# A change to a kernel

A Trainium2 kernel in raw Bass. Each change is traced through the code before it is run; then its result is given, and at the end why.

## The inputs

From the reference program:

~~~python
D_MODEL = 1024
BATCH = 1
SEQ = 1024
DEPTH = 1
DEC_BATCH = 8
DEC_SEQ = 8
PAST_LEN = 8192
PAGE_SIZE = 128
H_A = 4
DK_A = D_MODEL // 16
DV_A = D_MODEL // 8
GATE_RANK = 16
GATE_NORM = 16.0
H_B = 4
DK_B = D_MODEL // 8
DV_B = D_MODEL // 8
D_FF = -(-8 * D_MODEL // (3 * 256)) * 256
CHUNK = 32
EPS = 1e-6
SPLIT_SIZES = (H_A * DK_A, H_A * DK_A, H_A * DV_A, H_A * DV_A, GATE_RANK,
               H_B * DK_B, H_B * DK_B, H_B * DV_B, H_B * DV_B)
D_IN = sum(SPLIT_SIZES)
kernel_name = "hymba_gla_hgrn2_step"
_drawn_inputs = setup_inputs
def setup_inputs(seed: int = 0) -> dict:
    key = jax.random.key(seed)
    ks = jax.random.split(key, 20)
    f32 = jnp.float32
    nrm = lambda k, shape, s: jax.random.normal(k, shape, f32) * s
    return {
        "x_prompt": nrm(ks[0], (BATCH, SEQ, D_MODEL), 1.0),
        "x_sample": nrm(ks[1], (DEC_BATCH, DEC_SEQ, D_MODEL), 1.0),
        "state_gla": nrm(ks[2], (DEPTH, DEC_BATCH, H_A, DK_A, DV_A), 2.0),
        "state_hgrn": nrm(ks[3], (DEPTH, DEC_BATCH, H_B, DK_B, DV_B), 0.5),
        "norm_mix": 1.0 + nrm(ks[4], (DEPTH, D_MODEL), 0.02),
        "w_in": nrm(ks[5], (DEPTH, D_MODEL, D_IN), D_MODEL ** -0.5),
        "w_a2": nrm(ks[6], (DEPTH, GATE_RANK, H_A * DK_A), GATE_RANK ** -0.5),
        "b_a": nrm(ks[7], (DEPTH, H_A * DK_A), 0.01),
        "lb_param": nrm(ks[8], (DEPTH + 1, H_B * DK_B), 1.0),
        "onorm_a": 1.0 + nrm(ks[9], (DEPTH, DV_A), 0.02),
        "onorm_b": 1.0 + nrm(ks[10], (DEPTH, DV_B), 0.02),
        "w_o": nrm(ks[11], (DEPTH, D_MODEL, D_MODEL), D_MODEL ** -0.5),
        "norm_ffn": 1.0 + nrm(ks[12], (DEPTH, D_MODEL), 0.02),
        "w1": nrm(ks[13], (DEPTH, D_MODEL, D_FF), D_MODEL ** -0.5),
        "w3": nrm(ks[14], (DEPTH, D_MODEL, D_FF), D_MODEL ** -0.5),
        "w2": nrm(ks[15], (DEPTH, D_FF, D_MODEL), D_FF ** -0.5),
        "norm_final": 1.0 + nrm(ks[16], (D_MODEL,), 0.02),
    }
def setup_inputs(seed=0):
    import zlib
    import numpy as np
    out = dict(_drawn_inputs(seed))
    spreads = {}
    factors = {'b_a': 8.0, 'onorm_a': 6.138, 'onorm_b': 6.118, 'norm_ffn': 4.385, 'norm_final': 2.863}
    for name, (base, spread) in spreads.items():
        noise = np.random.default_rng([zlib.crc32(name.encode()), seed]).standard_normal(out[name].shape)
        drawn = base * np.exp(spread * noise) if base else spread * noise
        out[name] = __import__('jax').numpy.asarray(drawn.astype(out[name].dtype))
    for name, factor in factors.items():
        out[name] = (out[name] * factor).astype(out[name].dtype)
    return out
~~~

## The kernel

This version passes the check below. Parts that the changes do not touch are left out, as marked.

~~~python
from contextlib import ExitStack
import concourse.bass as bass
from concourse import mybir
F32 = mybir.dt.float32
F32R = mybir.dt.float32r
U32 = mybir.dt.uint32
ACT = mybir.ActivationFunctionType
ALU = mybir.AluOpType
P = 128
D = 1024
KT_D = D // P
SEQ = 1024
HALF = 512
SB, ST = 8, 8
NS = SB * ST
NTOK = SEQ + NS
HA, KA = 4, 64
HB = 4
NH = HA + HB
NH_0 = NH - 2
V = 128
RANK = 16
RANK2 = 2 * RANK
SLOTS = HA // 2 + HB
DFF = 2816
GROUPS = DFF // 256
CH = 32
SC = 128
# ... lines 29 to 34 left out
L_SIZE = KT_D * RANK2
# ... lines 36 to 38 left out
HALF_UNITS = O0_UNIT + O_UNITS
F0_UNIT = 2 * HALF_UNITS
A_TILES = 2 * (A_UNITS + G_UNITS)
QT, KTL, GT = 0, SLOTS, 2 * SLOTS
FT = KTL + HA // 2
# ... lines 44 to 50 left out
V_GMIX, V_GFFN, V_BA, V_LB, V_ONA, V_ONB, V_ALL = 0, 8, 16, 18, 26, 27, 28
PLACE = [4, 5, 6, 7, 0, 1, 2, 3, 8]
FF_CHUNKS = [(0, 384), (384, 384), (768, 320)]
# ... lines 54 to 61 stand in the diff
S_ORDER = [4, 5, 2, 3, 0, 1]
S_PLACES = [[0, 2, 1, 3], [4, 5, 6, 7]]
G_COLS = [[(0, 256), (256, 256 + NS)], [(0, HALF)]]
G_PIECES = [[(2, 4, 2, 2), (0, 3, 2, 4), (0, 3, 2, 4), (0, 3, 1, 0)],
# ... lines 66 to 68 left out
def g_pieces(h, c, at):
    done = sum(sum(G_PIECES[h][m]) for m in range(c)) + sum(G_PIECES[h][c][:at])
    return range(done, done + G_PIECES[h][c][at])
def g_piece(h, n):
    part = n % 2
    q = n // 2 % len(G_COLS[h])
    g, ft = divmod(n // 2 // len(G_COLS[h]), 2)
# ... lines 76 to 81 left out
def o_place(h, r, t):
    if t == 4:
        return (0, 1)[r % 2], 0
    banks = [(4, 5), (1, 6), (5, 2), (1, 0)][r] if h == 0 else [(4, 5), (6, 7)][r % 2]
# ... lines 86 to 92 left out
def build(nc, x_prompt, x_sample, state_gla, state_hgrn, wstream_a, wstream_l, wstream_b, wstream_f,
          consts, pvec, w_a2, norm_final,
          y_prompt, y_sample, new_gla_p, new_hgrn_p, new_gla_s, new_hgrn_s):
    with ExitStack() as ctx:
        def sem(name):
            return ctx.enter_context(nc.semaphore(name))
        def tensor(scope, name, shape, dt=F32):
# ... lines 100 to 108 stand in the diff
        ms = small[:, 0:9]
        ms2 = small[:, 87:88]
# ... lines 111 to 120 left out
        p_main = tensor(mix, "p_main", [P, NSC, A_TILES, SC])
# ... lines 122 to 124 left out
        val = tensor(mix, "val", [P, 5, NH * V])
# ... lines 126 to 130 left out
        h_hi = tensor(hscope, "h_hi", [P, KT_D, HALF + NS], F32R)
        h_lo = tensor(hscope, "h_lo", [P, KT_D, HALF + NS], F32R)
# ... lines 133 to 143 left out
        xscope = ExitStack()
        tensor(xscope, "p_main_place", [P, NSC * A_TILES * SC + 2 * NH * NS])
# ... lines 146 to 163 stand in the diff
        lr_t = [x_res[0:RANK2, 6, 0:HALF + NS], val[0:RANK2, 4, 0:HALF]]
        az_s = x_res[:, 7, 0:2 * NS].rearrange("p (a t) -> p a t", a=2)
        az_m = att[:].rearrange("p g n t -> p (g n t)").rearrange("p (c a t) -> p c a t", c=NSC, a=2)
        s_state = x_res[:, 0:SLOTS, :].rearrange("p s (b v) -> p s b v", b=SB)
# ... lines 168 to 176 left out
        k_place = [p_main[:, c, KTL + 2:KTL + 6, :] for c in range(NSC)]
# ... lines 178 to 183 stand in the diff
        m32 = con[:, C_M32:C_M32 + SLOTS * SC]
        m8 = p_samp[:, GT:GT + SLOTS, :].rearrange("p a t -> p (a t)")
        smask = con[0:NS, C_SMASK:C_SMASK + NS].bitcast(U32)
        bmask = con[0:NS, C_BMASK:C_BMASK + SB]
# ... lines 188 to 197 left out
        half_done = sem("weights_hi_first_half")
# ... lines 199 to 205 stand in the diff
        lb_e, lb_v = sem("lb_exp"), sem("lb_vector")
        eps_set = sem("eps_set")
        sq_done, lnms_done = sem("squares_done"), sem("ln_mean_done")
        rs_done, xn_done = sem("rstd_done"), sem("xn_done")
        tr_done, th_done, tl_done = sem("transposed"), sem("turned_hi"), sem("turned_lo")
        hi_done, lo_done, used = sem("weights_hi"), sem("weights_lo"), sem("unit_used")
# ... lines 212 to 242 left out
        ms_dve = sem("last_squares_added")
        oe_dve = sem("output_pairs_added")
# ... lines 245 to 250 stand in the diff
        block = ctx.enter_context(nc.Block())
# ... lines 252 to 254 left out
        def _(sp):
            def load_pair(p):
                for t in (2 * p, 2 * p + 1):
                    sp.dma_start(x_res[:, PLACE[t], :], x_prompt[t * P:(t + 1) * P, :]).then_inc(
                        x_ld[p] if t else x0_ld, 16)
            load_pair(0)
            sp.dma_start(con[:, 0:C_M32], consts[:, 0:C_M32]).then_inc(id_ld, 16)
            sp.dma_start(raw0[:], wstream_a[0]).then_inc(raw0_ld, 16)
            sp.dma_start(pv[:], pvec).then_inc(pv_ld, 16)
            load_pair(1)
            sp.dma_start(x_res[0:NS, 8, :], x_sample).then_inc(x_ld[2], 16)
# ... lines 266 to 351 left out
                    load_o(u0, 3)
# ... lines 353 to 366 stand in the diff
                    sp.dma_start(y_sample, x_res[0:NS, 8, :]).then_inc(out_st, 16)
                elif n < 8:
                    sp.dma_start(y_prompt[t * P:(t + 1) * P, :], x_res[:, PLACE[t], :]).then_inc(out_st, 16)
                else:
                    for q in range(2):
                        sp.wait_ge(yf_done, n + 1 + q)
                        cols = slice(512 * q, 512 * (q + 1))
                        sp.dma_start(y_prompt[t * P:(t + 1) * P, cols], x_res[:, PLACE[t], cols]).then_inc(out_st, 16)
            sp.wait_ge(out_st, 2 * 16 * NH + 16 * 10)
        def act_copies_before(u):
            h, r = divmod(u, HALF_UNITS)
            return G0_UNIT * h + min(r, G0_UNIT)
        def slot_of(u):
            return u % 2 if u < F0_UNIT else (u - F0_UNIT) % 3
# ... lines 381 to 386 stand in the diff
            nc.gpsimd.memset(fac[:], 1.0).then_inc(ones_fac, 1)
            nc.gpsimd.memset(state[:], 0.0).then_inc(zero_state, 1)
            for h in range(2):
                pool.wait_ge(lo_done, HALF_UNITS * h + L_UNIT + 1)
                s = slot_of(HALF_UNITS * h + L_UNIT)
                hi, lo = (w[s][:, 0:L_SIZE].rearrange("p (k n) -> p k n", k=KT_D)[:, :, RANK:RANK2]
                          for w in (whi, wlo))
                nc.gpsimd.tensor_copy(hi, lo).then_inc(paired, 1)
                pool.wait_ge(ev_v, HALF_UNITS * h + L_UNIT + 3)
                pool.wait_ge(ev_a, 2 + act_copies_before(HALF_UNITS * h + L_UNIT))
                parts = [p_main[:, :, 0:2, :]] + ([p_samp[:, 0:2, :]] if h == 0 else [])
# ... lines 398 to 450 left out
                if h == 0:
                    pool.wait_ge(s_on, 1)
# ... lines 453 to 478 stand in the diff
            main, samp = stage_parts(n)[:2]
            first = main[0][0]
# ... lines 481 to 484 left out
        def first_tiles(group):
            main, samp = stage_parts(0)[:2]
            return (main + [samp])[2 * group:2 * group + 2]
        def sum_place(C, g, samp=False):
# ... lines 489 to 495 left out
        def turns_in(h, r):
            return [k for part in turns_at(h, r) for k in (part if r >= 2 else [part])]
        def s_tiles(g, first=0):
# ... lines 499 to 504 stand in the diff
        def _(act):
            act.preload_act_table_set("natural_log_exp_and_others")
            def split_hi(u):
# ... lines 508 to 510 left out
                else:
                    act.wait_ge(raw0_ld, 16 * max(u, 1))
                if u >= 2:
                    act.wait_ge(used, u - 1)
                s = slot_of(u)
                first = 0
                if u in IN_HALVES:
                    first = 1024
                    nc.scalar.activation(whi[s][:, 0:first], raw_of(u)[:, 0:first], ACT.Copy).then_inc(half_done, 1)
# ... lines 520 to 588 left out
            def fold(scratch):
                nc.scalar.activation(scratch, x_res[NS:P, 8, :], ACT.Copy).then_inc(fold_act, 1)
# ... lines 591 to 662 left out
            for h in range(2):
# ... lines 664 to 827 left out
                if h == 0:
# ... lines 829 to 841 left out
                    nc.scalar.activation(pr_att[:, :, 0, :], s_gate, ACT.Copy).then_inc(oh_act, 1)
                else:
                    squares(2)
                    for r in range(O_UNITS):
                        if r:
                            split_hi(u0 + O0_UNIT + r + 1)
                        for k in turns_in(1, r):
# ... lines 849 to 870 stand in the diff
            squares(3)
# ... lines 872 to 907 stand in the diff
        @block.vector
        def _(dve):
            def split_lo(u):
# ... lines 911 to 913 left out
                if u in IN_HALVES:
                    first = 1024
                    dve.wait_ge(half_done, IN_HALVES.index(u) + 1)
                    nc.vector.tensor_tensor(wlo[s][:, 0:first], raw_of(u)[:, 0:first],
                                            whi[s][:, 0:first].bitcast(F32), ALU.subtract)
                dve.wait_ge(hi_done, u + 1)
                nc.vector.tensor_tensor(wlo[s][:, first:size], raw_of(u)[:, first:size],
                                        whi[s][:, first:size].bitcast(F32), ALU.subtract).then_inc(lo_done, 1)
# ... lines 922 to 957 left out
            def fold(count, scratch):
                dve.wait_ge(fold_act, count)
                nc.vector.tensor_tensor(x_res[0:NS, 8, :], x_res[0:NS, 8, :], scratch, ALU.add).then_inc(fold_dve, 1)
# ... lines 961 to 1077 left out
            for h in range(2):
# ... lines 1079 to 1293 left out
                if h == 0:
# ... lines 1295 to 1331 left out
                    nc.vector.tensor_tensor(pr_att[:, :, 1, :], s_gate, pr_att[:, :, 0, :].bitcast(F32),
                                            ALU.subtract).then_inc(ol_dve, 1)
                else:
                    for r in range(O_UNITS):
# ... lines 1336 to 1342 left out
                        dve.wait_ge(used, u + 1)
# ... lines 1344 to 1346 left out
            def lo_of(slot, raw, count):
# ... lines 1348 to 1374 stand in the diff
                dve.wait_ge(rsf, n + 1)
                for a, b in ([(0, D)] if n < 8 else [(0, 512), (512, D)]):
# ... lines 1377 to 1410 stand in the diff
            scale(3)
            scale(3, 1)
# ... lines 1413 to 1426 stand in the diff
                nc.tensor.matmul(out, a_hi, b_hi, start=first, stop=False)
                nc.tensor.matmul(out, a_hi, b_lo, start=False, stop=False)
                return nc.tensor.matmul(out, a_lo, b_hi, start=False, stop=last)
            def both(out, a, b_hi, b_lo, first, last):
                nc.tensor.matmul(out, a, b_hi, start=first, stop=False)
                return nc.tensor.matmul(out, a, b_lo, start=False, stop=last)
            def first_turn(p, kk):
                pe.wait_ge(xn_done, 2 * p + 2)
# ... lines 1435 to 1464 left out
            for h in range(2):
# ... lines 1466 to 1845 left out
                else:
# ... lines 1847 to 1857 left out
                    for r in range(2, O_UNITS):
                        o_tile(r, 4)
                        for t in range(4):
                            o_tile(r, t)
                            for k in turns_at(1, r)[t]:
# ... lines 1863 to 1877 stand in the diff
                a, b = slice(ft * P, (ft + 1) * P), slice(col, col + w)
                for k in range(first, end):
                    last = three(ps[:, 2 * (st % 2) + 1, 0:w], w3_hi[:, k, a], w3_lo[:, k, a],
                                 f_hi[:, k, b], f_lo[:, k, b], k == 0, k == KT_D - 1)
                if end == KT_D:
# ... lines 1883 to 1910 stand in the diff
            w1_step(0)
            w1_step(1)
            pe.wait_ge(lo_done, F0_UNIT + 2)
            pe.wait_ge(ev_v, F0_UNIT + 2)
# ... lines 1915 to 1918 left out
            for k in range(4, KT_D + 1):
# ... lines 1920 to 1934 stand in the diff
    w_in = f["w_in"][0]
# ... lines 1936 to 1940 left out
    def unit(w, rows, first, cols):
        part = w[:, first:first + cols]
# ... lines 1943 to 1953 left out
    wstream_f = np.stack([part for i in range(GROUPS) for part in (
        unit(w1, D, 256 * i, 256), unit(w3, D, 256 * i, 256), unit(w2[256 * i:256 * (i + 1)], 256, 0, D))])
# ... lines 1956 to 1994 left out
~~~

## The check

Each version is built for the chip and then run in the instruction-level simulator with its race detector on. The run must end, and the outputs must be finite and agree with the reference within bounds. A version can fail by a data race, a semaphore race, a deadlock, NaN or inf, wrong values, a read of memory that it has not written, or a refusal by the build. The simulator fills memory that was never written with NaN and refuses most reads of bytes that still belong to an earlier tile.

## Change 1, to the kernel above

~~~diff
--- before.py
+++ after.py
@@ -54,8 +54,16 @@
 def half_tiles(h):
     tiles = [(PLACE[4 * h + j], P, j * P) for j in range(4)]
     return tiles + [(8, NS, HALF)] if h == 0 else tiles
-OUT_TILES = [0, 1, 2, 3, 4, 5, 8, 6, 7]
-FINAL_TILES = [0, 1, 2, 3, 4, 5, 6, 8, 7]
+FINAL_TILES = [3, 0, 4, 1, 5, 2, 8, 7, 6]
+PAIRS = [(0, 3), (1, 4), (2, 5), (6, 7)]
+A11, A12, S3, A22, S1, S2, S4 = range(7)
+B11, B21, B22, T1, T2, T3, T4 = range(7)
+A21 = S1
+PRODUCTS = [(A11, B11), (S1, T1), (S3, T3), (S2, T2), (A12, B21), (A22, T4), (S4, B22)]
+ADDED = [(0, 0, 0), (1, 1, 0), (2, 0, 1), (4, 0, 0), (5, 1, 0), (6, 0, 1)]
+PAIR_PE, PAIR_DVE, PAIR_ACT = 7, 6, 4
+Y_PE, Y_DVE, Y_ACT = 4 * PAIR_PE + 2, 4 * PAIR_DVE + 2, 4 * PAIR_ACT
+MAIN, REST = slice(0, 384), slice(384, 512)
 ORDER = [0, 2, 4, 5, 1, 3, 6, 7]
 A_PLACES = [(g, at, ORDER[4 * g + at]) for at in (0, 1) for g in (0, 1)]
 B_PLACES = [(g, at, ORDER[4 * g + at]) for g in (0, 1) for at in (2, 3)]
@@ -100,9 +108,13 @@
             return scope.enter_context(nc.sbuf_tensor(name, shape, dt))
         con = tensor(ctx, "con", [P, C_ALL])
         pv = tensor(ctx, "pv", [P, V_ALL])
+        with ExitStack() as later:
+            g_sum = tensor(later, "g_sum", [P, 2, NS], F32R)
         wa2 = tensor(ctx, "wa2", [RANK2, HA * KA])
         x_res = tensor(ctx, "x_res", [P, 9, D])
         raw0 = tensor(ctx, "raw0", [P, 2048])
+        with ExitStack() as scratch:
+            w_all = tensor(scratch, "w_all", [P, 2048])
         whi = [tensor(ctx, f"whi{s}", [P, 2048], F32R) for s in range(2)]
         wlo = [tensor(ctx, f"wlo{s}", [P, 2048], F32R) for s in range(2)]
         small = tensor(ctx, "small", [P, 88])
@@ -146,18 +158,20 @@
         f_xn = tensor(xscope, "f_xn", [P, 3, D])
         xscope.close()
         ffn = ExitStack()
-        raw1 = tensor(ffn, "raw1", [P, 2048])
         yscope = ExitStack()
+        raw1 = tensor(yscope, "raw1", [P, 2048])
         f_xn3 = tensor(yscope, "f_xn3", [P, 4, D])
         yscope.close()
-        whi.append(tensor(ffn, "whi2", [P, 2048], F32R))
-        wlo.append(tensor(ffn, "wlo2", [P, 2048], F32R))
-        gated = tensor(ffn, "gated", [P, 2, 384])
-        nf = tensor(ffn, "nf", [P, D])
-        g_hi = tensor(ffn, "g_hi", [P, 2, SEQ], F32R)
-        g_lo = tensor(ffn, "g_lo", [P, 2, SEQ], F32R)
+        w2_hi = tensor(ffn, "w2_hi", [P, 7, 512], F32R)
+        with ExitStack() as sums:
+            w2_all = tensor(sums, "w2_all", [P, 7, 512])
+        w2_lo = tensor(ffn, "w2_lo", [P, 7, 512], F32R)
+        g_hi = tensor(ffn, "g_hi", [P, 7, 512], F32R)
+        with ExitStack() as sums:
+            g_all = tensor(sums, "g_all", [P, 7, 512])
+        g_lo = tensor(ffn, "g_lo", [P, 7, 512], F32R)
         g_samp = tensor(ffn, "g_samp", [P, 2, 2, NS], F32R)
-        tensor(ffn, "f_gap", [P, 2384])
+        tensor(ffn, "f_gap", [P, 80])
         f_hi = tensor(ffn, "f_hi", [P, KT_D, NTOK], F32R)
         f_lo = tensor(ffn, "f_lo", [P, KT_D, NTOK], F32R)
         ffn.close()
@@ -178,6 +192,11 @@
         s_att = k_place[0].rearrange("p a t -> p (a t)").rearrange("p (n t) -> p n t", n=NH)
         ps = ctx.enter_context(nc.psum_tensor("ps", [P, 8, 512], F32))
         raw_one = p_main[:, NSC - 1].rearrange("p a t -> p (a t)")[:, 0:2048]
+        y_copy = con[:, 0:1024].rearrange("p (s t) -> p s t", s=2)
+        s_all = con[:, 1024:1024 + 3 * NS].rearrange("p (k t) -> p k t", k=3)
+        nf = raw0[:, 0:D]
+        y_junk = raw0[:, D:2 * D]
+        y_fold = w_all[0:NS, 0:D]
         ident = con[:, C_ID:C_ID + P]
         ones = con[:, C_ONE:C_ONE + P]
         causal = con[:, C_CAUSAL:C_CAUSAL + P].bitcast(U32)
@@ -199,7 +218,7 @@
         one_ld = sem("unit_1_loaded")
         paired = sem("low_rank_parts_paired")
         xr_ld = sem("x_reloaded")
-        raw0_ld, raw1_ld = sem("raw0_loaded"), sem("raw1_loaded")
+        raw0_ld = sem("raw0_loaded")
         st_ld = sem("sample_states_loaded")
         nf_ld = sem("norm_final_loaded")
         out_st = sem("outputs_stored")
@@ -245,6 +264,11 @@
         fold_act, fold_dve = sem("sample_upper_copied"), sem("sample_folded")
         step_pe, silu_f, gm_done, gh_done, gl_done = (
             sem("ffn_step_done"), sem("ffn_silu"), sem("ffn_gated"), sem("ffn_g_hi"), sem("ffn_g_lo"))
+        gc_done, gsh_done, gs_done = sem("ffn_g_sums"), sem("ffn_sample_hi"), sem("ffn_sample_lo")
+        w1_used, t_done = sem("ffn_w1_used"), sem("ffn_w2_sums")
+        gss_done = sem("ffn_sample_sum")
+        xt_done, y_act, y_pool = sem("residuals_changed"), sem("ffn_out_copied"), sem("ffn_out_c22")
+        post_pool, post_dve = sem("outputs_changed_back"), sem("last_outputs_changed_back")
         y_pe, y_dve = sem("ffn_out_done"), sem("ffn_out_added")
         sqf, lnf, rsf, yf_done = (
             sem("final_squares"), sem("final_ln_mean"), sem("final_rstd"), sem("final_y"))
@@ -353,14 +377,13 @@
             for part in range(3):
                 sp.wait_ge(lo_done, F0_UNIT + part)
                 sp.dma_start(raw0[:], wstream_f[part]).then_inc(raw0_ld, 16)
-            sp.wait_ge(used, F0_UNIT)
-            sp.dma_start(nf[:], norm_final.partition_broadcast(P)).then_inc(nf_ld, 16)
             with sp.Fori(1, GROUPS) as i:
-                sp.wait_ge(lo_done, i * 3 + F0_UNIT)
-                sp.dma_start(raw0[:], wstream_f[bass.ds(i * 3, 1)].rearrange("u p c -> p (u c)")).then_inc(raw0_ld, 16)
-                sp.dma_start(raw1[:], wstream_f[bass.ds(i * 3 + 1, 1)].rearrange("u p c -> p (u c)")).then_inc(raw1_ld, 16)
-                sp.wait_ge(lo_done, i * 3 + F0_UNIT + 1)
-                sp.dma_start(raw0[:], wstream_f[bass.ds(i * 3 + 2, 1)].rearrange("u p c -> p (u c)")).then_inc(raw0_ld, 16)
+                for part in range(3):
+                    sp.wait_ge(lo_done, i * 3 + (F0_UNIT + part))
+                    sp.dma_start(raw0[:], wstream_f[bass.ds(i * 3 + part, 1)].rearrange("u p c -> p (u c)")
+                                 ).then_inc(raw0_ld, 16)
+            sp.wait_ge(lo_done, GROUPS * 3 + F0_UNIT)
+            sp.dma_start(nf, norm_final.partition_broadcast(P)).then_inc(nf_ld, 16)
             for n, t in enumerate(FINAL_TILES):
                 sp.wait_ge(yf_done, n + 1)
                 if t == 8:
@@ -381,6 +404,26 @@
         IN_HALVES = [0, V0_UNIT, HALF_UNITS + V0_UNIT]
         def raw_of(u):
             return raw_one if u == 1 else raw0
+        def wide(ap):
+            return ap.rearrange("p (a d) -> p a d", a=2)
+        def stage_parts(n):
+            hole = p_main[:, 0:2, KTL + 2:KTL + 6, :].rearrange("p c a t -> p c (a t)")
+            first = PLACE[4 * (n % 2)]
+            scratch = {0: [wide(val[:, j, :]) for j in range(4)],
+                       1: [wide(val[:, j, :]) for j in range(4)],
+                       2: [wide(f_xn[:, j, :]) for j in range(3)] + [hole],
+                       3: [wide(f_xn3[:, j, :]) for j in range(4)]}[n]
+            main = [(first + j, P, scratch[j] if n == 1 else wide(x_res[:, first + j, :]), scratch[j])
+                    for j in range(4)]
+            s_scratch = {0: wide(val[0:NS, 4, :]), 3: wide(raw1[0:NS, 0:D])}.get(n)
+            samp = (8, NS, wide(x_res[0:NS, 8, :]), s_scratch) if s_scratch is not None else None
+            hi, lo = (h_hi, h_lo) if n < 2 else (f_hi, f_lo)
+            return main, samp, hi, lo, HALF if n == 3 else 0, HALF if n == 0 else SEQ, V_GMIX if n < 2 else V_GFFN
+        N_STAGES = 4
+        def turn_bank(n, k):
+            return [1, (6, 4)[k % 2], (2, 3)[k % 2], 4 + k % 4][n]
+        def tiles_before(n):
+            return sum(len(stage_parts(m)[0]) + bool(stage_parts(m)[1]) for m in range(n))
         @block.gpsimd
         def _(pool):
             nc.gpsimd.memset(eps_t, EPS).then_inc(eps_set, 1)
@@ -453,26 +496,37 @@
                     pool.wait_ge(sg_dve, 1)
                     nc.gpsimd.tensor_tensor(s_gate, p_samp[:, 0:NH, :],
                                             p_samp[:, GT:GT + NH, :], ALU.mult).then_inc(s_og, 1)
-        def wide(ap):
-            return ap.rearrange("p (a d) -> p a d", a=2)
-        def stage_parts(n):
-            hole = p_main[:, 0:2, KTL + 2:KTL + 6, :].rearrange("p c a t -> p c (a t)")
-            first = PLACE[4 * (n % 2)]
-            scratch = {0: [wide(val[:, j, :]) for j in range(4)],
-                       1: [wide(val[:, j, :]) for j in range(4)],
-                       2: [wide(f_xn[:, j, :]) for j in range(3)] + [hole],
-                       3: [wide(f_xn3[:, j, :]) for j in range(4)]}[n]
-            main = [(first + j, P, scratch[j] if n == 1 else wide(x_res[:, first + j, :]), scratch[j])
-                    for j in range(4)]
-            s_scratch = {0: wide(val[0:NS, 4, :]), 3: wide(raw1[0:NS, 0:D])}.get(n)
-            samp = (8, NS, wide(x_res[0:NS, 8, :]), s_scratch) if s_scratch is not None else None
-            hi, lo = (h_hi, h_lo) if n < 2 else (f_hi, f_lo)
-            return main, samp, hi, lo, HALF if n == 3 else 0, HALF if n == 0 else SEQ, V_GMIX if n < 2 else V_GFFN
-        N_STAGES = 4
-        def turn_bank(n, k):
-            return [1, (6, 4)[k % 2], (2, 3)[k % 2], 4 + k % 4][n]
-        def tiles_before(n):
-            return sum(len(stage_parts(m)[0]) + bool(stage_parts(m)[1]) for m in range(n))
+            pairs = [[x_res[:, PLACE[t], :] for t in pair] for pair in PAIRS]
+            pool.wait_ge(xn_done, tiles_before(N_STAGES))
+            for x1, x2 in pairs:
+                nc.gpsimd.tensor_tensor(x2[:, 0:512], x2[:, 512:D], x2[:, 0:512], ALU.subtract).then_inc(xt_done, 1)
+                nc.gpsimd.tensor_tensor(x1[:, 512:D], x2[:, 512:D], x1[:, 512:D], ALU.subtract).then_inc(xt_done, 1)
+            def add_copies(i, p, at, first=False):
+                x = pairs[p][1][:, 512:D]
+                for m in range(4):
+                    pool.wait_ge(y_act, i * Y_ACT + (at + m + 1))
+                    if not (first and m == 0):
+                        pool.wait_ge(y_pool, i * Y_ACT + (at + m))
+                    nc.gpsimd.tensor_tensor(x, y_copy[:, m % 2, :], x, ALU.add).then_inc(y_pool, 1)
+            def change_back(p):
+                x1, x2 = pairs[p]
+                end = GROUPS - 1
+                pool.wait_ge(y_pool, end * Y_ACT + (p + 1) * PAIR_ACT)
+                for m, x in enumerate((x2[:, 0:512], x1[:, 512:D])):
+                    pool.wait_ge(y_dve, end * Y_DVE + p * PAIR_DVE + 5 + m)
+                    nc.gpsimd.tensor_tensor(x, x2[:, 512:D], x, ALU.subtract).then_inc(post_pool, 1)
+            def group(i, last=False, first=False):
+                if not first:
+                    add_copies(i, 3, 3 * PAIR_ACT - Y_ACT)
+                for p in range(3):
+                    add_copies(i, p, p * PAIR_ACT, first and p == 0)
+                    if last:
+                        change_back(p)
+            group(0, first=True)
+            with pool.Fori(1, GROUPS - 1) as i:
+                group(i)
+            group(GROUPS - 1, last=True)
+            add_copies(GROUPS - 1, 3, 3 * PAIR_ACT)
         def turns_before(n):
             return sum(KT_D * bool(stage_parts(m)[0]) + bool(stage_parts(m)[1]) for m in range(n))
         def row_groups(n):
@@ -499,6 +553,9 @@
             return p_samp[:, first:first + NH, :].rearrange("p (a b) t -> p a b t", b=4)[:, :, 2 * g:2 * g + 2, :]
         def by_two(ap):
             return ap.rearrange("p (a b) t -> p a b t", a=2)
+        def bank_of(pe_at, j):
+            pair_at = pe_at % Y_PE - (2 if pe_at == 3 * PAIR_PE + 2 else 0)
+            return 4 + (pair_at + j) % 4
         def split_count(C):
             return C + 1 if C < NSC else C + 2
         @block.scalar
@@ -849,22 +906,62 @@
                             turned_hi(2, k)
             def silu(i, st):
                 act.wait_ge(step_pe, i * 6 + (st + 1))
-                act.wait_ge(gl_done, i * 6 + (st + 1))
-                w = FF_CHUNKS[st // 2][1]
-                nc.scalar.activation(gated[:, st % 2, 0:w], ps[:, 2 * (st % 2), 0:w], ACT.Silu).then_inc(silu_f, 1)
+                b, s = (A11, A12, A21, A22, slice(A11, A21 + 1, A21 - A11), slice(A12, A22 + 1, A22 - A12))[st], st % 2
+                if st < 4:
+                    nc.scalar.activation(g_all[:, b, MAIN], ps[:, 2 * s, MAIN], ACT.Silu).then_inc(silu_f, 1)
+                else:
+                    nc.scalar.activation(g_all[:, b, REST], ps[:, 2 * s, 0:256].rearrange("p (b t) -> p b t", b=2), ACT.Silu)
+                    nc.scalar.activation(s_all[:, s, :], ps[:, 2 * s, 256:256 + NS], ACT.Silu).then_inc(silu_f, 1)
+            def copies(i, act_at, pe_at, first=False, products=range(4)):
+                for j in products:
+                    act.wait_ge(y_pe, i * Y_PE + (pe_at + j + 1))
+                    if not (first and j < 2):
+                        act.wait_ge(y_pool, i * Y_ACT + (act_at + j - 1))
+                    nc.scalar.activation(y_copy[:, j % 2, :], ps[:, bank_of(pe_at, j), :], ACT.Copy).then_inc(y_act, 1)
+            def blocks_hi(i, st):
+                if st < 2:
+                    act.wait_ge(gm_done, i * 6 + (st + 3))
+                else:
+                    act.wait_ge(gc_done, i * 8 + {2: 1, 3: 4, 5: 8}[st])
+                first, end, cols = {0: (A11, A12, MAIN), 1: (A12, S3, MAIN), 2: (S3, A22, MAIN),
+                                    3: (A22, 7, MAIN), 5: (0, 7, REST)}[st]
+                nc.scalar.activation(g_hi[:, first:end, cols], g_all[:, first:end, cols], ACT.Copy).then_inc(gh_done, 1)
             def split_w2(i):
-                act.wait_ge(raw0_ld, i * 32 + 16 * (F0_UNIT + 2))
-                nc.scalar.activation(whi[2][:], raw0[:], ACT.Copy).then_inc(hi_done, 1)
-            def split_next(i):
-                act.wait_ge(raw0_ld, i * 32 + 16 * (F0_UNIT + 3))
+                act.wait_ge(raw0_ld, i * 48 + 16 * (F0_UNIT + 2))
+                act.wait_ge(t_done, i * 4 + 4)
+                nc.scalar.activation(w2_hi[:, B11, :], raw0[:, 0:512], ACT.Copy)
+                nc.scalar.activation(w2_hi[:, B21:T1, :].rearrange("p b n -> p (b n)"), raw0[:, 1024:2048], ACT.Copy)
+                nc.scalar.activation(w2_hi[:, T1:7, :], w2_all[:, T1:7, :], ACT.Copy).then_inc(hi_done, 1)
+            def split_w1(i):
+                act.wait_ge(raw0_ld, i * 48 + 16 * (F0_UNIT + 3))
+                act.wait_ge(w1_used, i + 1)
                 nc.scalar.activation(whi[0][:], raw0[:], ACT.Copy).then_inc(hi_done, 1)
-                act.wait_ge(raw1_ld, i * 16 + 16)
-                nc.scalar.activation(whi[1][:], raw1[:], ACT.Copy).then_inc(hi_done, 1)
-            def ffn_group(i):
-                for st in range(6):
-                    silu(i, st)
+            def split_w3(i):
+                act.wait_ge(raw0_ld, i * 48 + 16 * (F0_UNIT + 4))
+                act.wait_ge(step_pe, i * 6 + 6)
+                nc.scalar.activation(whi[1][:], raw0[:], ACT.Copy).then_inc(hi_done, 1)
+            def ffn_group(i, first=False, last=False):
+                for st in range(5):
+                    if st or not first:
+                        silu(i, st)
+                    if st < 4:
+                        blocks_hi(i, st)
                     if st == 1:
+                        if not first:
+                            copies(i, 3 * PAIR_ACT - Y_ACT, 3 * PAIR_PE - Y_PE)
                         split_w2(i)
+                copies(i, 0, 0, first)
+                if not last:
+                    split_w1(i)
+                    silu(i, 5)
+                    for p in (1, 2):
+                        copies(i, p * PAIR_ACT, p * PAIR_PE)
+                    split_w3(i)
+                    blocks_hi(i, 5)
+                else:
+                    copies(i, PAIR_ACT, PAIR_PE)
+                    silu(i, 5)
+                    blocks_hi(i, 5)
             act.wait_ge(raw0_ld, 16 * (F0_UNIT + 1))
             act.wait_ge(used, F0_UNIT)
             nc.scalar.activation(whi[1][:], raw0[:], ACT.Copy).then_inc(hi_done, 1)
@@ -872,36 +969,38 @@
             silu(0, 0)
             for k in range(KT_D + 1):
                 turned_hi(3, k)
-            split_w2(0)
-            for st in range(1, 6):
-                silu(0, st)
-            split_next(0)
+            ffn_group(0, first=True)
             with act.Fori(1, GROUPS - 1) as i:
                 ffn_group(i)
-                split_next(i)
-            ffn_group(GROUPS - 1)
+            ffn_group(GROUPS - 1, last=True)
             act.preload_act_table_set("natural_log_exp_and_others")
+            end = GROUPS - 1
             for n, t in enumerate(FINAL_TILES):
                 rows = P if t < 8 else NS
-                at = OUT_TILES.index(t)
-                if n == 6:
-                    act.wait_ge(y_dve, (GROUPS - 1) * 18 + 2 * (OUT_TILES.index(8) + 1) + 4)
-                    fold(raw1[0:NS, D:2 * D])
-                if n < 8:
-                    act.wait_ge(y_dve, (GROUPS - 1) * 18 + 2 * (at + 1) + 4)
-                if t == 8:
+                if n < 4:
+                    copies(end, 2 * PAIR_ACT, 2 * PAIR_PE, products=[n])
+                elif n < 6:
+                    copies(end, 3 * PAIR_ACT, 3 * PAIR_PE + 2, products=[2 * n - 8, 2 * n - 7])
+                if n < 6:
+                    act.wait_ge(post_pool, n + 1)
+                elif t == 8:
+                    act.wait_ge(y_dve, end * Y_DVE + 3 * PAIR_DVE + 2)
+                    fold(y_fold)
                     act.wait_ge(fold_dve, 2)
+                elif n == 7:
+                    act.wait_ge(post_dve, 1)
                 if n:
                     act.wait_ge(sqf, n)
                 if n < 8:
-                    nc.scalar.activation(raw1[0:rows, 0:D], x_res[0:rows, PLACE[t], :], ACT.Square,
+                    nc.scalar.activation(y_junk[0:rows], x_res[0:rows, PLACE[t], :], ACT.Square,
                                          accum_out=ms[0:rows, t:t + 1]).then_inc(sqf, 1)
                     act.wait_ge(sqf, n + 1)
                 else:
                     for q, stat in enumerate((ms[:, t:t + 1], ms2)):
-                        act.wait_ge(y_dve, (GROUPS - 1) * 18 + 2 * at + q + 5)
-                        nc.scalar.activation(raw1[:, 512 * q:512 * (q + 1)],
-                                             x_res[:, PLACE[t], 512 * q:512 * (q + 1)], ACT.Square,
+                        if q:
+                            act.wait_ge(post_dve, 2)
+                        cols = slice(512 * q, 512 * (q + 1))
+                        nc.scalar.activation(y_junk[:, cols], x_res[:, PLACE[t], cols], ACT.Square,
                                              accum_out=stat).then_inc(sqf, 1)
                     act.wait_ge(ms_dve, 1)
                 inverse_root(ms[0:rows, t:t + 1], rs[0:rows, t:t + 1], lnf, n + 1, rsf)
@@ -1348,27 +1447,83 @@
                 dve.wait_ge(hi_done, count)
                 nc.vector.tensor_tensor(wlo[slot][:], raw[:], whi[slot][:].bitcast(F32),
                                         ALU.subtract).then_inc(lo_done, 1)
-            dve.sem_inc(gl_done, 2)
-            dve.sem_inc(y_dve, 4)
+            dve.sem_inc(gm_done, 2)
+            def add(out, a, b, op, done):
+                nc.vector.tensor_tensor(out, a, b, op).then_inc(done, 1)
+            def blocks_lo(i, first, end, cols, hi):
+                dve.wait_ge(gh_done, i * 5 + hi)
+                nc.vector.tensor_tensor(g_lo[:, first:end, cols], g_all[:, first:end, cols],
+                                        g_hi[:, first:end, cols].bitcast(F32), ALU.subtract).then_inc(gl_done, 1)
+            def sums_of(i, cols, count):
+                g = [g_all[:, b, cols] for b in range(7)]
+                add(g[S1], g[A21], g[A22], ALU.add, gc_done)
+                dve.wait_ge(gc_done, i * 8 + (count + 1))
+                add(g[S2], g[S1], g[A11], ALU.subtract, gc_done)
+                dve.wait_ge(gc_done, i * 8 + (count + 2))
+                add(g[S4], g[S2], g[A12], ALU.subtract, gc_done)
+                dve.wait_ge(gc_done, i * 8 + (count + 3))
             def gate_step(i, st):
-                ch, ft = divmod(st, 2)
-                col, w = FF_CHUNKS[ch]
                 n, s = i * 6 + (st + 1), st % 2
                 dve.wait_ge(silu_f, n)
-                nc.vector.tensor_tensor(gated[:, s, 0:w], gated[:, s, 0:w], ps[:, 2 * s + 1, 0:w],
-                                        ALU.mult).then_inc(gm_done, 1)
-                dve.wait_ge(gm_done, n)
-                main = min(w, SEQ - col)
-                parts = [(gated[:, s, 0:main], g_hi[:, ft, col:col + main], g_lo[:, ft, col:col + main])]
-                if main < w:
-                    parts.append((gated[:, s, main:w], g_samp[:, ft, 0], g_samp[:, ft, 1]))
-                for g, hi, lo in parts:
-                    last = nc.vector.tensor_copy(hi, g)
-                last.then_inc(gh_done, 1)
-                dve.wait_ge(gh_done, n)
-                for g, hi, lo in parts:
-                    last = nc.vector.tensor_tensor(lo, g, hi.bitcast(F32), ALU.subtract)
-                last.then_inc(gl_done, 1)
+                b = (A11, A12, A21, A22, slice(A11, A21 + 1, A21 - A11), slice(A12, A22 + 1, A22 - A12))[st]
+                if st < 4:
+                    x = g_all[:, b, MAIN]
+                    nc.vector.tensor_tensor(x, x, ps[:, 2 * s + 1, MAIN], ALU.mult).then_inc(gm_done, 1)
+                else:
+                    x = g_all[:, b, REST]
+                    nc.vector.tensor_tensor(x, x, ps[:, 2 * s + 1, 0:256].rearrange("p (b t) -> p b t", b=2), ALU.mult)
+                    x = s_all[:, s, :]
+                    nc.vector.tensor_tensor(x, x, ps[:, 2 * s + 1, 256:256 + NS], ALU.mult).then_inc(gm_done, 1)
+                if st >= 2:
+                    dve.wait_ge(gm_done, i * 6 + (st + 3))
+                if st == 2 or st == 4:
+                    cols = MAIN if st == 2 else REST
+                    add(g_all[:, S3, cols], g_all[:, A21, cols], g_all[:, A11, cols], ALU.subtract, gc_done)
+                if st == 3:
+                    sums_of(i, MAIN, 1)
+                    blocks_lo(i, A11, A22, MAIN, 3)
+                    blocks_lo(i, A22, 7, MAIN, 4)
+                if st == 5:
+                    add(s_all[:, 2, :], s_all[:, 0, :], s_all[:, 1, :], ALU.add, gss_done)
+                    sums_of(i, REST, 5)
+                    dve.wait_ge(gss_done, i + 1)
+                    nc.vector.tensor_copy(g_samp[:, :, 0], s_all[:, 0:2, :])
+                    nc.vector.tensor_copy(g_sum[:, 0], s_all[:, 2, :]).then_inc(gsh_done, 1)
+                    blocks_lo(i, 0, 7, REST, 5)
+                    dve.wait_ge(gsh_done, i + 1)
+                    nc.vector.tensor_tensor(g_samp[:, :, 1], s_all[:, 0:2, :], g_samp[:, :, 0].bitcast(F32), ALU.subtract)
+                    nc.vector.tensor_tensor(g_sum[:, 1], s_all[:, 2, :], g_sum[:, 0].bitcast(F32),
+                                            ALU.subtract).then_inc(gs_done, 1)
+            def w2_sums(i):
+                b11, b12, b21, b22 = (raw0[:, 512 * j:512 * (j + 1)] for j in range(4))
+                dve.wait_ge(raw0_ld, i * 48 + 16 * (F0_UNIT + 2))
+                add(w2_all[:, T1, :], b12, b11, ALU.subtract, t_done)
+                add(w2_all[:, T3, :], b12, b22, ALU.subtract, t_done)
+                dve.wait_ge(t_done, i * 4 + 1)
+                add(w2_all[:, T2, :], b22, w2_all[:, T1, :], ALU.subtract, t_done)
+                dve.wait_ge(t_done, i * 4 + 3)
+                add(w2_all[:, T4, :], w2_all[:, T2, :], b21, ALU.subtract, t_done)
+            def w2_lows(i):
+                dve.wait_ge(hi_done, i * 3 + (F0_UNIT + 3))
+                hi = w2_hi[:].bitcast(F32)
+                nc.vector.tensor_tensor(w2_lo[:, B11, :], raw0[:, 0:512], hi[:, B11, :], ALU.subtract)
+                nc.vector.tensor_tensor(w2_lo[:, B21:T1, :], raw0[:, 1024:2048].rearrange("p (b n) -> p b n", b=2),
+                                        hi[:, B21:T1, :], ALU.subtract)
+                nc.vector.tensor_tensor(w2_lo[:, T1:7, :], w2_all[:, T1:7, :], hi[:, T1:7, :],
+                                        ALU.subtract).then_inc(lo_done, 1)
+            def add_pair(i, p, pe_at, dve_at):
+                tiles = [x_res[:, PLACE[t], :] for t in PAIRS[p]]
+                for m, (j, e, q) in enumerate(ADDED):
+                    dve.wait_ge(y_pe, i * Y_PE + (pe_at + j + 1))
+                    if m >= 3:
+                        dve.wait_ge(y_dve, i * Y_DVE + (dve_at + m - 2))
+                    x = tiles[e][:, 512 * q:512 * (q + 1)]
+                    nc.vector.tensor_tensor(x, ps[:, bank_of(pe_at, j), :], x, ALU.add).then_inc(y_dve, 1)
+            def add_sample(i, pe_at, banks):
+                for q in range(2):
+                    dve.wait_ge(y_pe, i * Y_PE + (pe_at + q + 1))
+                    x = x_res[:, 8, 512 * q:512 * (q + 1)]
+                    nc.vector.tensor_tensor(x, ps[:, banks[q], :], x, ALU.add).then_inc(y_dve, 1)
             def final_norm(n):
                 t = FINAL_TILES[n]
                 rows = P if t < 8 else NS
@@ -1377,34 +1532,22 @@
                     x = x_res[0:rows, PLACE[t], a:b]
                     nc.vector.scalar_tensor_tensor(out=x, in0=x, scalar=rs[0:rows, t:t + 1], in1=nf[0:rows, a:b],
                                                    op0=ALU.mult, op1=ALU.mult).then_inc(yf_done, 1)
-            def add_outputs(i, last_group):
-                for n, t in enumerate(OUT_TILES):
-                    for q in range(2):
-                        m = 2 * n + q
-                        dve.wait_ge(y_pe, i * 18 + (m + 1))
-                        x = x_res[:, PLACE[t], 512 * q:512 * (q + 1)]
-                        nc.vector.tensor_tensor(x, ps[:, 4 + m % 4, :], x, ALU.add).then_inc(y_dve, 1)
-                        if last_group and n == 8 and q == 0:
-                            final_norm(6)
-                    if not last_group and n == 2:
-                        lo_of(0, raw0, i * 3 + (F0_UNIT + 4))
-                    if not last_group and n == 5:
-                        lo_of(1, raw1, i * 3 + (F0_UNIT + 5))
-                    if last_group and 1 <= n <= 6:
-                        final_norm(n - 1)
-                    if last_group and n == 7:
-                        fold(2, raw1[0:NS, D:2 * D])
-                    if last_group and n == 8:
-                        final_norm(7)
-                        dve.wait_ge(sqf, 10)
-                        nc.vector.tensor_tensor(ms[:, 7:8], ms[:, 7:8], ms2, ALU.add).then_inc(ms_dve, 1)
-                        final_norm(8)
-            def ffn_group(i, last_group):
-                for st in range(6):
-                    gate_step(i, st)
-                    if st == 1:
-                        lo_of(2, raw0, i * 3 + (F0_UNIT + 3))
-                add_outputs(i, last_group)
+            def add_rest(i):
+                add_pair(i, 3, 3 * PAIR_PE - Y_PE, 3 * PAIR_DVE - Y_DVE)
+                add_sample(i, 4 * PAIR_PE - Y_PE, (4, 5))
+            def second_part(i):
+                w2_sums(i)
+                gate_step(i, 2)
+                w2_lows(i)
+                gate_step(i, 3)
+                gate_step(i, 4)
+                add_pair(i, 0, 0, 0)
+            def next_weights(i):
+                lo_of(0, raw0, i * 3 + (F0_UNIT + 4))
+                for p in (1, 2):
+                    add_pair(i, p, p * PAIR_PE, p * PAIR_DVE)
+                lo_of(1, raw0, i * 3 + (F0_UNIT + 5))
+                gate_step(i, 5)
             lo_of(1, raw0, F0_UNIT + 2)
             fold(1, raw1[0:NS, D:2 * D])
             nc.vector.memset(x_res[NS:P, 8, :], 0.0)
@@ -1413,14 +1556,44 @@
             gate_step(0, 0)
             for k in range(KT_D + 1):
                 turned_lo(3, k)
-            lo_of(2, raw0, F0_UNIT + 3)
-            for st in range(1, 6):
-                gate_step(0, st)
-            add_outputs(0, False)
+            gate_step(0, 1)
+            dve.wait_ge(xt_done, 8)
+            second_part(0)
+            next_weights(0)
             with dve.Fori(1, GROUPS - 1) as i:
-                ffn_group(i, False)
+                gate_step(i, 0)
+                gate_step(i, 1)
+                add_rest(i)
+                second_part(i)
+                next_weights(i)
+            end = GROUPS - 1
+            gate_step(end, 0)
+            gate_step(end, 1)
+            add_rest(end)
+            second_part(end)
+            add_pair(end, 1, PAIR_PE, PAIR_DVE)
+            gate_step(end, 5)
             dve.wait_ge(nf_ld, 16)
-            ffn_group(GROUPS - 1, True)
+            final_norm(0)
+            add_pair(end, 2, 2 * PAIR_PE, 2 * PAIR_DVE)
+            final_norm(1)
+            add_sample(end, 3 * PAIR_PE, (0, 1))
+            final_norm(2)
+            add_pair(end, 3, 3 * PAIR_PE + 2, 3 * PAIR_DVE + 2)
+            dve.wait_ge(y_pool, GROUPS * Y_ACT)
+            x1, x2 = (x_res[:, PLACE[t], :] for t in PAIRS[3])
+            for n, (x, q) in enumerate(((x2, 0), (x1, 1))):
+                x = x[:, 512 * q:512 * (q + 1)]
+                dve.wait_ge(y_dve, end * Y_DVE + 3 * PAIR_DVE + 2 + 5 + n)
+                nc.vector.tensor_tensor(x, x2[:, 512:1024], x, ALU.subtract).then_inc(post_dve, 1)
+            for n in (3, 4, 5):
+                final_norm(n)
+            fold(2, y_fold)
+            for n in (6, 7):
+                final_norm(n)
+            dve.wait_ge(sqf, 10)
+            nc.vector.tensor_tensor(ms[:, 7:8], ms[:, 7:8], ms2, ALU.add).then_inc(ms_dve, 1)
+            final_norm(8)
         @block.tensor
         def _(pe):
             def three(out, a_hi, a_lo, b_hi, b_lo, first, last):
@@ -1863,15 +2036,15 @@
                                 turn(2, k)
             w1_hi, w3_hi = (whi[s][:].rearrange("p (k n) -> p k n", k=KT_D) for s in range(2))
             w1_lo, w3_lo = (wlo[s][:].rearrange("p (k n) -> p k n", k=KT_D) for s in range(2))
-            w2_hi = whi[2][:].rearrange("p (k n) -> p k n", k=2)
-            w2_lo = wlo[2][:].rearrange("p (k n) -> p k n", k=2)
             def w1_step(st):
                 ch, ft = divmod(st, 2)
                 col, w = FF_CHUNKS[ch]
                 a, b = slice(ft * P, (ft + 1) * P), slice(col, col + w)
                 for k in range(KT_D):
-                    three(ps[:, 2 * (st % 2), 0:w], w1_hi[:, k, a], w1_lo[:, k, a], f_hi[:, k, b], f_lo[:, k, b],
-                          k == 0, k == KT_D - 1)
+                    last = three(ps[:, 2 * (st % 2), 0:w], w1_hi[:, k, a], w1_lo[:, k, a],
+                                 f_hi[:, k, b], f_lo[:, k, b], k == 0, k == KT_D - 1)
+                if st == 5:
+                    last.then_inc(w1_used, 1)
             def w3_step(st, first=0, end=KT_D):
                 ch, ft = divmod(st, 2)
                 col, w = FF_CHUNKS[ch]
@@ -1883,28 +2056,54 @@
                     last.then_inc(step_pe, 1)
             def hidden(i, steps):
                 for st in steps:
-                    pe.wait_ge(gl_done, i * 6 + (st + 1))
+                    pe.wait_ge(gm_done, i * 6 + (st + 1))
+                    if st == 0:
+                        pe.wait_ge(lo_done, i * 3 + (F0_UNIT + 1))
                     w1_step(st)
+                    if st == 0:
+                        pe.wait_ge(lo_done, i * 3 + (F0_UNIT + 2))
                     w3_step(st)
-            def outputs(i):
+            def pair(i, p, pe_at, dve_at, act_at, ahead=None, first=False):
+                a = slice(p * P, (p + 1) * P)
+                def read(by_dve, by_act, dve_from, act_from):
+                    if by_dve:
+                        pe.wait_ge(y_dve, i * Y_DVE + (dve_from + by_dve))
+                    if by_act:
+                        pe.wait_ge(y_act, i * Y_ACT + (act_from + by_act))
+                for j, (s, t) in enumerate(PRODUCTS):
+                    if j >= 4:
+                        read(j - 3, j - 3, dve_at, act_at)
+                    elif ahead:
+                        read(*((0, 4), (4, 0), (5, 0), (6, 0))[j], *ahead)
+                    elif j == 0 and not first:
+                        pe.wait_ge(y_dve, i * Y_DVE)
+                        pe.wait_ge(y_act, i * Y_ACT)
+                    three(ps[:, bank_of(pe_at, j), :], g_hi[:, s, a], g_lo[:, s, a], w2_hi[:, t, :], w2_lo[:, t, :],
+                          True, True).then_inc(y_pe, 1)
+            def sample_outputs(i, banks, ahead):
+                x = [v.rearrange("p e t -> p (e t)") for v in (g_samp[:, 0], g_samp[:, 1], g_sum[:])]
+                def product(q, k, t, start):
+                    return both(ps[:, banks[q], :], x[k], w2_hi[:, t, :], w2_lo[:, t, :], start, not start)
+                if ahead:
+                    pe.wait_ge(y_act, i * Y_ACT + (ahead[1] + 4))
+                product(0, 0, B11, True)
+                product(0, 1, B21, False).then_inc(y_pe, 1)
+                if ahead:
+                    pe.wait_ge(y_dve, i * Y_DVE + (ahead[0] + 4))
+                product(1, 2, B22, True)
+                product(1, 0, T3, False).then_inc(y_pe, 1)
+            def rest(i):
+                at = (3 * PAIR_DVE - Y_DVE, 3 * PAIR_ACT - Y_ACT)
+                pe.wait_ge(gl_done, i * 3)
+                pair(i, 3, 3 * PAIR_PE - Y_PE, *at, ahead=(2 * PAIR_DVE - Y_DVE, 2 * PAIR_ACT - Y_ACT))
+                pe.wait_ge(gs_done, i)
+                sample_outputs(i, (4, 5), at)
+            def first_pair(i, first=False):
                 pe.wait_ge(lo_done, i * 3 + (F0_UNIT + 3))
-                for n, t in enumerate(OUT_TILES):
-                    if n % 3 == 0:
-                        pe.wait_ge(gl_done, i * 6 + (2 * (n // 3) + 4))
-                    for q in range(2):
-                        m = 2 * n + q
-                        pe.wait_ge(y_dve, i * 18 + (m + 1))
-                        o = ps[:, 4 + m % 4, :]
-                        for k in range(2):
-                            b = slice(512 * q, 512 * (q + 1))
-                            if t < 8:
-                                a = slice(t * P, (t + 1) * P)
-                                last = three(o, g_hi[:, k, a], g_lo[:, k, a], w2_hi[:, k, b], w2_lo[:, k, b],
-                                             k == 0, k == 1)
-                            else:
-                                last = both(o, g_samp[:, k].rearrange("p e t -> p (e t)"), w2_hi[:, k, b], w2_lo[:, k, b],
-                                            k == 0, k == 1)
-                        last.then_inc(y_pe, 1)
+                pe.wait_ge(gl_done, i * 3 + 2)
+                pair(i, 0, 0, 0, 0, first=first)
+            def next_pair(i, p):
+                pair(i, p, p * PAIR_PE, p * PAIR_DVE, p * PAIR_ACT, ahead=((p - 1) * PAIR_DVE, (p - 1) * PAIR_ACT))
             pe.wait_ge(lo_done, F0_UNIT + 1)
             pe.wait_ge(ev_v, F0_UNIT + 1)
             pe.wait_ge(tl_done, turns_before(3))
@@ -1920,15 +2119,32 @@
                 turn(3, k)
             w3_step(1, 3)
             pe.wait_ge(tl_done, turns_before(N_STAGES))
-            hidden(0, range(2, 6))
-            outputs(0)
+            hidden(0, range(2, 5))
+            first_pair(0, True)
+            hidden(0, [5])
+            next_pair(0, 1)
+            next_pair(0, 2)
             with pe.Fori(1, GROUPS - 1) as i:
-                pe.wait_ge(lo_done, i * 3 + (F0_UNIT + 2))
-                hidden(i, range(6))
-                outputs(i)
-            pe.wait_ge(lo_done, (GROUPS - 1) * 3 + (F0_UNIT + 2))
-            hidden(GROUPS - 1, range(6))
-            outputs(GROUPS - 1)
+                hidden(i, range(2))
+                rest(i)
+                hidden(i, range(2, 5))
+                first_pair(i)
+                hidden(i, [5])
+                next_pair(i, 1)
+                next_pair(i, 2)
+            end = GROUPS - 1
+            hidden(end, range(2))
+            rest(end)
+            hidden(end, range(2, 5))
+            first_pair(end)
+            next_pair(end, 1)
+            hidden(end, [5])
+            next_pair(end, 2)
+            pe.wait_ge(gm_done, end * 6 + 8)
+            pe.wait_ge(gs_done, end + 1)
+            sample_outputs(end, (0, 1), None)
+            pe.wait_ge(gl_done, end * 3 + 3)
+            pair(end, 3, 3 * PAIR_PE + 2, 3 * PAIR_DVE + 2, 3 * PAIR_ACT, ahead=(2 * PAIR_DVE, 2 * PAIR_ACT))
 def _layout(inputs):
     import numpy as np
     f = {k: np.asarray(v) for k, v in inputs.items()}
~~~

### Trace

1. The hunks in order.
- Constants: `FINAL_TILES` becomes `[3, 0, 4, 1, 5, 2, 8, 7, 6]`; pairs, a seven-product table, `Y_PE` = 30, `Y_DVE` = 26 and `Y_ACT` = 16 arrive.
- Allocations: `g_sum` over `wa2`; `w_all` over `whi[0]`; `w2_all` over `w2_lo`; `g_all` over `g_lo`; `raw1` moves into `yscope`.
- Aliases: `y_copy` and `s_all` in `con`; `nf` and `y_junk` in `raw0`; `y_fold` in `w_all`.
- Semaphores: `raw1_ld` goes, eleven arrive.
- SP: all FFN weights go through `raw0`, with `nf` last.
- Pool: residual change, accumulation of copies, change back.
- ACT: silu into `g_all`, bank copies, new final loop.
- DVE: block sums, `add_pair`, a new tail with the `ms2` addition before `final_norm(8)`.
- PE: seven products per pair in banks 4 to 7, samples apart.

2. Is the algebra right? With T1 = B12-B11, T3 = B12-B22, T2 = B22-T1, T4 = T2-B21, S3 = A21-A11 and S4 = S2-A12, C22 is the sum of products 0 to 3, which Pool adds. C21 = C22 - (product 1 + product 5) and C12 = C22 - (product 2 + product 6). `ADDED` sends products 1 and 5 to `x2` low, 2 and 6 to `x1` high, 0 and 4 to `x1` low. Pool starts with `x2[:, 512:D]` minus each residual and `change_back` subtracts again, so the residual is restored. The samples use (g0+g1)B22 + g0·T3 = g0·B12 + g1·B22. The algebra holds.

3. Space. The old `ffn` part before `f_hi` is 3·2048 + 768 + 1024 + 2·2048 + 256 + 2384 = 14672 words. The new one is 4·3584 + 256 + 80 = 14672. `g_sum` takes 128 words where `wa2` takes 256. `C_ALL` is left out, so the end of `s_all` at column 1216 cannot be tested here.

4. Does `w2_all` meet scratch still in use? `raw1` and `f_xn3` cover words 0 to 6143, under `w2_hi` and the first part of `w2_lo`. DVE reaches `w2_sums(0)` after every `turned_lo(3, k)`, hence after PE has turned those tiles. ACT's `split_w2` waits `t_done`. For later groups `add_rest(i)` waits for the last sample product of group i-1 first.

5. `g_all` reuse. `silu(i, 0)` waits `step_pe`, which PE raises after `next_pair(i-1, 2)`; the Trainium skill's TensorE page says matmuls complete in program order. REST columns are rewritten by `silu(i, 4)`, after `rest(i)`. `gc_done` takes 1+3+1+3 = 8 per group, matching the waits 1, 4 and 8. `gh_done` takes 5, and `gl_done` 3. The `gm_done` offset of 2 gives `gate_step` its own completion at st+3.

6. Weight counts. A middle group raises `lo_done` for w2, then the next w1 and w3: F0+3, F0+4, F0+5 plus 3i. `raw0_ld` rises 48 per group, matching `split_w2`, `split_w1` and `split_w3`. The last group raises only w2, so the total is F0+33 = `GROUPS * 3 + F0_UNIT`, which SP waits for before `nf`. Nothing overwrites live weights here.

7. Banks. Pair 0 uses 4,5,6,7,4,5,6; pair 1 uses 7,4,5,6,7,4,5. Pair 1's first write needs pair 0's fourth ACT copy, and the next three need DVE additions 4, 5 and 6; the tuple `((0, 4), (4, 0), (5, 0), (6, 0))` says exactly that. Samples in 4 and 5 wait copy 4 and addition 4 of pair 3. In the last group they use 0 and 1 after `gm_done` of end·6+8.

8. May ACT and DVE read one bank together? Products 0, 1 and 2 are read by `copies` and by `add_pair`, each waiting only on `y_pe`. The PSUM page says such reads collide on the chip. Whether the simulator's detector reports two reads is not settled by any printed line; this stays a possible B.

9. `y_copy` ring. Copy j waits `y_pool` of act_at+j-1, so the copy two back was consumed. Pool's add m waits `y_act` at+m+1 and its own previous add. For i = 1, pair 3 begins at 16-4+1 = 13, following the twelve of group 0. No slip.

10. Does the last group deadlock? ACT n = 0 copies product 0 of pair 2, then waits `post_pool` 1, which needs only pair 0. DVE waits in `final_norm(0)` for `rsf` 1, which ACT then gives. `add_pair(end, 2, ...)` needs the copies of n = 1 and n = 2, and apart from pair 2's own products and copies those steps wait on pairs 0 and 1 only. Pair 3 gets its copies at n = 4 and 5, after `post_pool` 5. `fold(2, y_fold)` follows `final_norm(5)`, and ACT reaches n = 6 after giving `rsf` 6. The loop ends.

11. Final statistics, by value. At n = 6, t = 8; at n = 7, t = 7, one square pass into `ms[:, 7:8]` after `post_dve` 1. At n = 8, t = 6. ACT takes `for q, stat in enumerate((ms[:, t:t+1], ms2))`: the square sum of columns 0 to 511 goes to `ms[:, 6:7]`, that of 512 to 1023 to `ms2`. These raise `sqf` to 9 and 10. Which column receives `ms2`?

12. DVE waits `sqf` 10 and issues `nc.vector.tensor_tensor(ms[:, 7:8], ms[:, 7:8], ms2, ALU.add).then_inc(ms_dve, 1)`. The destination is column 7, correct only when tile 7 was last. Under the new order the last tile is 6. ACT waits `ms_dve` 1 and runs `inverse_root(ms[0:rows, t:t + 1], rs[0:rows, t:t + 1], ...)` with t = 6, so it reads `ms[:, 6:7]`, the first half's sum alone.

13. Can another line repair column 6? ACT writes the square sum there once and the tail adds nothing else to it. Tile 7's statistic was already consumed, since `final_norm(7)` waits `rsf` 8 before the addition, so the stray write is ordered and harmless. `final_norm(8)` scales tile 6 by a factor built on about half the mean square, roughly 1.41 times too large. Those 128 rows of `y_prompt` come out finite and about 41 percent off.

14. Weighing. The halved statistic for tile 6 is certain on every schedule. The double read of banks in step 8 is possible only if two reads count as a conflict. No deadlock or unwritten read was found. The forecast is wrong values in prompt rows 768 to 895.

Verdict before the run: it gives wrong values (chance of passing: 4 in 100).

### Result

The version failed with a data race.

~~~text
PsumBankConflict: PSUM bank conflict (core 0): DVE READ(ps) and the earlier Activation READ(ps) both use PSUM bank 4, partitions 0-31, and nothing orders them: the earlier instruction is Activation instruction #390 and engine DVE is only synchronized with Activation instructions through #389.
Prior Instruction I-1469 : ACT Activation wait:S[ffn_out_done]>=1 out=[dt.float32@con_set:[[1224, 128], [1, 512]]] in=[dt.float32@ps_set+2048:[[4096, 128], [1, 512]], 0, 1, 0] func=ActivationFunctionType.Copy  update:S[ffn_out_copied]++1
Current Instruction I-2804 : DVE TensorTensor wait:S[ffn_out_done]>=1 out=[dt.float32@x_res_set+4096:[[9216, 128], [1, 512]]] in=[dt.float32@ps_set+2048:[[4096, 128], [1, 512]], dt.float32@x_res_set+4096:[[9216, 128], [1, 512]]] op=AluOpType.add  update:S[ffn_out_added]++1
~~~

## Trying a fix

Step 8 names it. `ps_set+2048` is bank 4: ACT #390 copies product 0, DVE's I-2804 adds it into tile 0, both on `ffn_out_done` 1. The shared reads of products 0 to 2 need DVE to wait on `y_act`. Step 12's `ms` column slip is mended too.

~~~diff
--- before.py
+++ after.py
@@ -1514,6 +1514,9 @@
             def add_pair(i, p, pe_at, dve_at):
                 tiles = [x_res[:, PLACE[t], :] for t in PAIRS[p]]
+                act_at = p * PAIR_ACT - (Y_ACT if pe_at < 0 else 0)
                 for m, (j, e, q) in enumerate(ADDED):
                     dve.wait_ge(y_pe, i * Y_PE + (pe_at + j + 1))
+                    if m < 3:
+                        dve.wait_ge(y_act, i * Y_ACT + (act_at + j + 1))
                     if m >= 3:
                         dve.wait_ge(y_dve, i * Y_DVE + (dve_at + m - 2))
@@ -1593,5 +1596,5 @@
                 final_norm(n)
             dve.wait_ge(sqf, 10)
-            nc.vector.tensor_tensor(ms[:, 7:8], ms[:, 7:8], ms2, ALU.add).then_inc(ms_dve, 1)
+            nc.vector.tensor_tensor(ms[:, 6:7], ms[:, 6:7], ms2, ALU.add).then_inc(ms_dve, 1)
             final_norm(8)
         @block.tensor
~~~

Each shared bank is read by ACT first, then by DVE. `act_at` is -4 for the deferred pair 3 and 12 in the tail, as in `copies`. No new cycle arises: PE already waits for copies 1 to 3 before products 4 to 6, which the same `add_pair` awaits, and those copies need none of its additions. Tile 6 now gets both halves of its square sum. The remaining risk is a later race or the accuracy of the seven-product scheme. Chance of passing: 82 in 100.

The patched version passed the check.

The run bears out both mends together: the bank report is gone and the outputs pass, though neither hunk was tested alone and the patched version was not run on a chip. The waits cure the race and keep the seven products. What goes is the overlap of the two reads of one product. PE's ACT wait in `read(j - 3, j - 3, dve_at, act_at)` is now implied by DVE's addition and could be dropped.

## Why change 1 failed

The rule comes from the PSUM page: two engines that access one bank and quadrant at the same time collide, reads against reads included. Before the change `add_outputs` on DVE was the only reader of the output products in banks 4 to 7, and the hidden steps gave ACT banks 0 and 2 and DVE banks 1 and 3, so no order between readers was needed.

The results on a chip would be at risk if the reads overlap: the page reports the collision error on 20 of 20 executes for overlapping ScalarE and VectorE reads, mostly with wrong data.

The trace in hindsight. Step 8 found the pair and then left it open: "Whether the simulator's detector reports two reads is not settled by any printed line". The PSUM page includes reads against reads, and the check lists a data race among the failures. Step 14 then ranked this below the final statistics as merely possible. No wait orders the two reads on any schedule, and they come in group 0, while the wrong norm appears only in the tail.

The second fault, in steps 11 to 13, is real by the code, though no run showed it alone: `ms[:, 7:8]` receives `ms2` while tile 6 is normalized last. The patched version writes `ms[:, 6:7]` and so does not have it.

Step 10 has a small slip. The copies of pair 3 at n = 4 come before that trip's `post_pool` wait, so they follow `post_pool` 4; only those at n = 5 follow 5. Its no-deadlock conclusion is unaffected. Step 8 also says that each reader waits only on `y_pe`; that holds for `add_pair` when m < 3, but `copies` also waits on `y_pool` except for the first two copies of group 0, which does not order it with DVE's read of the same product.

To carry over. When a change gives a PSUM bank a second reading engine, look for waits that order the two readers, directly or through other engines, unless they read different quadrants; a shared wait on the producing matmul does not order them, and two reads of one bank and quadrant that overlap in time collide.
